# A change to a kernel

A Trainium2 kernel in raw Bass. Each change is traced through the code before it is run; then its result is given, and at the end why.

## The inputs

From the reference program:

~~~python
D_MODEL = 1024
BATCH = 1
SEQ = 256
DEPTH = 2
GRID_W = 64
CTX_LEN = 256
N_EVEN = (DEPTH + 1) // 2
N_ODD = DEPTH // 2
N_MOD = 6
FNET_GROUPS = 4
FNET_GROUP_DIM = 128
FNET_WIDTH = FNET_GROUPS * FNET_GROUP_DIM
NA_HEADS = 8
NA_HEAD_DIM = 64
NA_WIDTH = NA_HEADS * NA_HEAD_DIM
NA_KH_MAX = 8
NA_KW = 16
EVEN_IN_WIDTH = FNET_WIDTH + 3 * NA_WIDTH
EVEN_MIX_WIDTH = FNET_WIDTH + NA_WIDTH
GQA_Q_HEADS = 12
GQA_KV_HEADS = 3
GQA_HEAD_DIM = 64
GQA_Q_WIDTH = GQA_Q_HEADS * GQA_HEAD_DIM
GQA_KV_WIDTH = GQA_KV_HEADS * GQA_HEAD_DIM
Q_BLOCK = 128
ROPE_THETA = 10000.0
S5_GROUPS = 16
S5_GROUP_DIM = 16
S5_WIDTH = S5_GROUPS * S5_GROUP_DIM
S5_STATE = 64
S5_DT_MIN = 0.001
S5_DT_MAX = 0.1
ODD_IN_WIDTH = GQA_Q_WIDTH + 2 * GQA_KV_WIDTH + S5_WIDTH
ODD_MIX_WIDTH = GQA_Q_WIDTH + S5_WIDTH
D_FF_DENSE = 2816
N_EXPERTS = 8
TOP_K = 2
D_FF_EXPERT = 3584
EPS = 1e-6
NEG_INF = -1e30
kernel_name = 'hybrid_fourier_natten_gqa_s5_moe_dit'
~~~

The reference program's inputs, by name, type and shape:

~~~text
x: float32 [1, 256, 1024]
c: float32 [1, 1024]
ctx: float32 [1, 256, 1024]
c_ctx: float32 [1024]
ev_mod_w: float32 [1, 1024, 6144]
ev_mod_b: float32 [1, 6144]
ev_norm_mix: float32 [1, 1024]
ev_norm_ffn: float32 [1, 1024]
ev_w_in: float32 [1, 1024, 2048]
ev_q_gain: float32 [1, 64]
ev_k_gain: float32 [1, 64]
ev_rpb: float32 [1, 8, 15, 31]
ev_w_out: float32 [1, 1024, 1024]
ev_ffn_w1: float32 [1, 1024, 2816]
ev_ffn_w3: float32 [1, 1024, 2816]
ev_ffn_w2: float32 [1, 2816, 1024]
od_mod_w: float32 [1, 1024, 6144]
od_mod_b: float32 [1, 6144]
od_norm_mix: float32 [1, 1024]
od_norm_ffn: float32 [1, 1024]
od_w_in: float32 [1, 1024, 1408]
od_q_gain: float32 [1, 64]
od_k_gain: float32 [1, 64]
od_s5_a_re: float32 [1, 2, 16, 64]
od_s5_a_im: float32 [1, 2, 16, 64]
od_s5_log_step: float32 [1, 2, 16]
od_s5_b_re: float32 [1, 2, 16, 64, 16]
od_s5_b_im: float32 [1, 2, 16, 64, 16]
od_s5_c_re: float32 [1, 2, 16, 16, 64]
od_s5_c_im: float32 [1, 2, 16, 16, 64]
od_s5_d: float32 [1, 256]
od_s5_glu_w: float32 [1, 256, 256]
od_s5_glu_b: float32 [1, 256]
od_w_out: float32 [1, 1024, 1024]
od_router_w: float32 [1, 1024, 8]
od_router_b: float32 [1, 8]
od_exp_w1: float32 [1, 8, 1024, 3584]
od_exp_w3: float32 [1, 8, 1024, 3584]
od_exp_w2: float32 [1, 8, 3584, 1024]
~~~

## The kernel

This version passes the check below. Parts that the changes do not touch are left out, as marked.

~~~python
from contextlib import ExitStack
import numpy as np
import concourse.bass as bass
from concourse import mybir
F32 = mybir.dt.float32
F32R = mybir.dt.float32r
I32 = mybir.dt.int32
ALU = mybir.AluOpType
ACT = mybir.ActivationFunctionType
AX = mybir.AxisListType.X
P = 128
D = 1024
# ... lines 13 to 31 left out
FG = [6, 6, 6, 4]
# ... lines 33 to 61 left out
RES_FFN = 8 * len(FG)
C_ID, C_REV, C_TRI, C_ONE, C_IOTA, C_MASK, C_COS, C_SIN = 0, 128, 256, 384, 512, 640, 704, 832
# ... lines 64 to 107 left out
def build(nc, a, out):
    ctx = ExitStack()
    with ctx:
# ... lines 111 to 114 left out
        bank = [ctx.enter_context(nc.psum_tensor(f"bank{i}", [P, 512], F32)) for i in range(8)]
# ... lines 116 to 162 left out
        ident = cst[:, C_ID:C_ID + P]
# ... lines 164 to 259 left out
        qk_turned, qk_act, qk_dve = sem("qk_turned"), sem("qk_act"), sem("qk_dve")
# ... lines 261 to 269 left out
        gate_psum, gate_ready = sem("gate_psum"), sem("gate_ready")
        res_psum, res_gated, res_done = sem("res_psum"), sem("res_gated"), sem("res_done")
# ... lines 272 to 280 left out
        pad_ready, lag_psum, lag_ready, we_turned, we_act, we_dve, u_turned, ut_act, ut_dve = (
            sem("pad_ready"), sem("lag_psum"), sem("lag_ready"), sem("we_turned"), sem("we_act"), sem("we_dve"),
            sem("u_turned"), sem("ut_act"), sem("ut_dve"))
        u_act, u_dve = sem("u_act"), sem("u_dve")
        s5_e, s5_e_used, s5_prev, s5_y, y_turned, y5s_ready = (
            sem("s5_e"), sem("s5_e_used"), sem("s5_prev"), sem("s5_y"), sem("y_turned"), sem("y5s_ready"))
# ... lines 287 to 344 left out
        NORMS = [(0, M_SH1, M_SC1, 4, 0), (0, M_SH2, M_SC2, 4, 8),
                 (1, M_SH1, M_SC1, 4, 8 + RES_FFN), (1, M_SH2, M_SC2, 2, 12 + RES_FFN)]
# ... lines 347 to 378 left out
        def _(sp):
# ... lines 380 to 409 left out
                else:
                    load(S_FFN + j, a["ffn_down"][2 * what[1] + what[2]], FG[what[1]] // 2 * 512)
            for n in range(3):
                load(S_IN_O + n, a["od_in"][n], IN_COLS[n][1] * DC // 2)
            sp.wait_ge(unit_done, F_UNITS)
            for i in range(2):
                sp.wait_ge(prod_saved[i], 16 * PAIRS)
            sp.dma_start(W_ET, scr_wet).then_inc(wet_landed, 16)
            sp.dma_start(W_O, scr_wo).then_inc(wo_landed, 16)
            sp.wait_ge(rot_saved, 16)
            sp.dma_start(S[:, 4608:6656], scr_rot).then_inc(rot_landed, 16)
            load(S_IN_O + 3, a["od_in"][3], IN_COLS[3][1] * DC // 2)
            sp.wait_ge(in_copied, 12)
            for s in range(2):
                sp.dma_start(scr_u[SEQ * s:SEQ * s + SEQ, :].rearrange("(t p) c -> p t c", p=P),
                             un[:, 2 - 2 * s:4 - 2 * s, :]).then_inc(u_saved, 16)
            sp.wait_ge(u_saved, 32)
            sp.dma_start(U, scr_u.rearrange("(a b) c -> a b c", b=CHUNK)).then_inc(u_landed, 16)
            sp.wait_ge(lag_ready, 1)
            sp.dma_start(scr_lag, lag.rearrange("p h m -> p (h m)")).then_inc(lag_saved, 16)
            sp.wait_ge(lag_saved, 16)
            for b in range(CHUNK):
                src = bass.AP(scr_lag.tensor, (CHUNK - 1 - b) * S5_DIM,
                              [[480, S5_DIM], [240, 2], [480 * S5_DIM, 8], [1, CHUNK * S5_DIM]])
                sp.dma_start(s5T[16 * b:16 * b + 16, :].rearrange("p (h x m) -> p h x m", h=2, x=8),
                             src).then_inc(t_landed, 16)
            for n in range(2):
                load(S_OUT_O + n, a["od_out"][n])
            def expert_half(e, n, u, wait):
                h = (2 * S_MOE + u) % HALVES
                if wait:
                    sp.wait_ge(unit_done, F_UNITS + E_UNITS * n + u - HALVES + 1)
                    sp.sem_inc(halves_reused, 1)
                sp.dma_start(ring[:, h, :], a["experts"][bass.ds(e, 1), u]
                             .rearrange("o p n -> p (o n)")).then_inc(half_landed[h], 16)
            def expert_weights(rnd):
                for u in range(HALVES):
                    if rnd == 0:
                        sp.wait_ge(*read(S_MOE - RING + u // 2))
                    expert_half(0, NE * rnd, u, rnd > 0)
                with sp.Fori(0, NE - 1) as e:
                    for u in range(HALVES, E_UNITS):
                        expert_half(e, e + NE * rnd, u, True)
                    for u in range(HALVES):
                        expert_half(e + 1, e + 1 + NE * rnd, u, True)
                for u in range(HALVES, E_UNITS):
                    expert_half(NE - 1, NE - 1 + NE * rnd, u, True)
            expert_weights(0)
            sp.wait_ge(flag_ready, 1)
            crowded = sp.value_load(flag[0:1, 0:1], min_val=0, max_val=1)
            with sp.If(crowded > 0):
                expert_weights(1)
                sp.wait_ge(final_ready, 8)
            for k in range(2 * LAT_TILES):
                h, t = divmod(k, 2)
                sp.wait_ge(final_ready, k + 1)
                sp.dma_start(out[0, t * P:(t + 1) * P, h * 512:(h + 1) * 512],
                             X[:, t, h * 512:(h + 1) * 512]).then_inc(out_done, 16)
            sp.wait_ge(out_done, 16 * 2 * LAT_TILES)
        @block.tensor
        def _(pe):
            def modulation(s):
                wait_slot(pe, S_MOD[s])
                g = [s < hi for _, hi in MOD_GROUPS].index(True)
                lo, hi = MOD_GROUPS[g]
                o = mod_bank(g)
                at = 30 - 2 * (s - lo)
                w = slot(S_MOD[s]).rearrange("p (k n) -> p k n", k=DC)
                for i in range(2):
                    for j in range(4):
                        c = 4 * i + j
                        mm = pe.matmul(o[32 * j:32 * j + 32, :], silc[:, c, at:at + 32], w[:, c, :],
                                       start=(s == lo and i == 0), stop=(s == hi - 1 and i == 1))
                mm.then_inc(mod_psum, 1)
            def modulation_turn(g):
                pe.wait_ge(mod_row, g + 1)
                lo, hi = MOD_GROUPS[g]
                n = 2 * (hi - lo)
                o, at = mod_turn_bank(g)
                for j in range(4):
# ... lines 490 to 495 stand in the diff
                for c in range(DC):
                    k = DC * q + c
                    if k >= 4:
                        pe.wait_ge(ht_act if k % 2 == 0 else ht_dve, k // 2 - 1)
                    for t in range(tiles):
                        mm = pe.transpose(bank[k % 4 + (4 if q < 2 else 0)][:, t * P:(t + 1) * P], XN(q, t)[:, c * P:(c + 1) * P], ident)
                    mm.then_inc(xn_turned, 1)
            def wait_ht(q):
                pe.wait_ge(ht_act, DC // 2 * (q + 1))
                pe.wait_ge(ht_dve, DC // 2 * (q + 1))
            def w_in_even():
                for c in range(DC):
                    if (0, c) in UNDER_IN:
                        modulation(UNDER_IN[0, c])
                    if c % 4 == 0:
                        pe.wait_ge(win_lo, c // 4 + 1)
                    pe.wait_ge(h0_lo, c + 1)
                    w = [v.rearrange("p (k n) -> p k n", k=4)[:, c % 4, :] for v in in_half(c // 4)[2:4]]
                    for t in range(TILES):
                        h = [v[c][:, t * P:(t + 1) * P] for v in (h0r, h0l)]
                        for y, (i, k) in enumerate(PASSES):
                            mm = pe.matmul(bank[IN_BANK[t]][:, :], h[i], w[k], start=(c == 0 and y == 0),
                                           stop=(c == DC - 1 and y == 2))
                        if c == DC - 1:
                            mm.then_inc(in_psum, 1)
                    if c == 3:
                        mm.then_inc(win_used, 1)
                for j in range(4, 16):
                    n, t = divmod(j, 4)
                    if j == 12:
                        modulation_turn(1)
                    pe.wait_ge(*((in_copied, j - 3) if j < 8 else (in_normed, j - 7)))
                    for c in range(DC):
                        x = 2 * n + c // 4
                        if (j, c) in UNDER_IN:
                            modulation(UNDER_IN[j, c])
                        if t == 0 and c % 4 == 0:
                            pe.wait_ge(win_lo, x + 1)
                        w = [v.rearrange("p (k n) -> p k n", k=4)[:, c % 4, :] for v in in_half(x)[2:4]]
                        h = [v[c][:, t * P:(t + 1) * P] for v in (h0r, h0l)]
                        for y, (i, k) in enumerate(PASSES):
                            mm = pe.matmul(bank[IN_BANK[j % 4]][:, :], h[i], w[k], start=(c == 0 and y == 0),
                                           stop=(c == DC - 1 and y == 2))
                        if t == 3 and c % 4 == 3 and c < DC - 1:
                            mm.then_inc(win_used, 1)
                    mm.then_inc(in_psum, 1)
            def qk_turn_even():
                for j in range(8):
                    n, c = divmod(j, 4)
                    if j in UNDER_TURN:
                        modulation(UNDER_TURN[j])
                    if c == 0:
                        pe.wait_ge(in_normed, 4 * (n + 1))
                    if j >= 2:
                        pe.wait_ge(qk_act if j % 2 == 0 else qk_dve, j // 2)
                    for t in range(TILES):
                        mm = pe.transpose(bank[j % 2][:, t * P:(t + 1) * P],
                                          hn[:, 1 + n, t, c * P:(c + 1) * P], ident)
                    mm.then_inc(qk_turned, 1)
            def fourier():
                pe.wait_ge(in_copied, 8)
                pe.wait_ge(in_normed, 8)
                pe.wait_ge(dft_landed, 16)
                for u in range(9):
                    if u in UNDER_FOUR:
                        modulation(UNDER_FOUR[u])
                    if u < 8:
                        s, g = divmod(u, 4)
                        if u >= 2:
                            pe.wait_ge(four_t, u - 1)
                        for k in range(2):
                            mm = pe.matmul(bank[4 + u % 2][:, 0:2 * HALF_F], hn[:, 0, 2 * s + k, g * P:(g + 1) * P],
                                           dft[:, 2 * HALF_F * k:2 * HALF_F * (k + 1)], start=(k == 0), stop=(k == 1))
                        mm.then_inc(four_a, 1)
                    if u >= 1:
                        v = u - 1
                        pe.wait_ge(four_t, v + 1)
                        if v >= 2:
                            pe.wait_ge(four_o, v - 1)
                        for k in range(2):
# ... lines 576 to 579 left out
            def attention(steps, j0):
                n = len(steps)
                for r in range(n + 2):
# ... lines 583 to 596 left out
                    if 1 <= r <= n:
                        for h in range(2):
# ... lines 599 to 602 left out
                            for c in range(steps[r - 1][2] // P):
                                mm = pe.transpose(bank[3 + i % 2][:, c * P:(c + 1) * P],
                                                  prob[:, i % 3, c * P:(c + 1) * P], ident)
# ... lines 606 to 622 left out
            def gate_row(q, x):
# ... lines 624 to 626 left out
                if k >= 1:
                    pe.wait_ge(gate_ready, k)
                else:
                    pe.wait_ge(four_o, 8)
                for j in range(4):
                    c = m + 4 * half + j
                    mm = pe.matmul(bank[7][:, j * P:(j + 1) * P], mod[layer][:, c, s:s + 1].to_broadcast([P, P]), ident,
                                   start=True, stop=True)
                mm.then_inc(gate_psum, 1)
            def w_out(slot0, tiles, oTv, r0, gate):
                for b in range(2 * tiles):
                    t, half = divmod(b, 2)
                    if t == 0:
                        wait_slot(pe, slot0 + half)
                    w = slot(slot0 + half).rearrange("p (k n) -> p k n", k=DC)
                    if slot0 == S_OUT_E and b == 3:
                        pe.wait_ge(mod_ready, 1)
                    if b >= 4:
                        pe.wait_ge(res_gated, r0 + b - 3)
                    for c in range(DC):
                        mm = pe.matmul(bank[3 + b % 4][:, :], oTv[:, c, t * P:(t + 1) * P],
                                       w[:, c, :], start=(c == 0), stop=(c == DC - 1))
                    mm.then_inc(res_psum, 1)
                    if b < tiles and gate == 0:
                        gate_row(gate, b)
                    if b == 0 and gate == 2:
                        gate_row(3, 1)
            def dense_swiglu(r0):
                for u, what in enumerate(F_ORDER):
                    pe.wait_ge(split_lo, u + 1)
                    if what[0] == "up":
                        n, m = what[1:]
                        w = [part(i, 2 * S_FFN + u).rearrange("p (k n) -> p k n", k=DC) for i in range(2)]
                        if n:
                            pe.wait_ge(up_silu if m == 0 else g_full, 2 * n)
                        if n in (6 // 2, 12 // 2, 18 // 2):
                            pe.wait_ge(res_gated, r0 + 8 * (n // 3) - 2 + 2 * m)
                        if u == 0:
                            for c in range(DC):
                                pe.wait_ge(ht_lo, c + 1)
                                for f in range(2):
                                    for x, (i, j) in enumerate(PASSES):
                                        mm = pe.matmul(bank[f][:, :], w[i][:, c, f * P:(f + 1) * P],
                                                       hTr[:, j, c, :], start=(c == 0 and x == 0),
                                                       stop=(c == DC - 1 and x == 2))
                        for f in range(2) if u else ():
                            for c in range(DC):
                                for x, (i, j) in enumerate(PASSES):
                                    mm = pe.matmul(bank[2 * m + f][:, :], w[i][:, c, f * P:(f + 1) * P],
                                                   hTr[:, j, c, :], start=(c == 0 and x == 0),
                                                   stop=(c == DC - 1 and x == 2))
                    else:
                        q, d, kh = what[1:]
                        k0, ks = sum(FG[:q]), FG[q] // 2
                        w = [part(i, 2 * S_FFN + u, ks * 512).rearrange("p (k n) -> p k n", k=ks) for i in range(2)]
                        if d == 1:
                            if kh == 1:
                                continue
                            pe.wait_ge(split_lo, u + 2)
                            pe.wait_ge(g_full, k0 + FG[q])
                            both = [[part(i, 2 * S_FFN + u + x, ks * 512).rearrange("p (k n) -> p k n", k=ks)
                                     for x in range(2)] for i in range(2)]
                            for t in range(TILES):
                                for c in range(FG[q]):
                                    for x, (i, j) in enumerate(PASSES):
                                        mm = pe.matmul(bank[t][:, :], gTr[:, i, c, t * P:(t + 1) * P],
                                                       both[j][c // ks][:, c % ks, :],
                                                       start=(c == 0 and x == 0), stop=(c == FG[q] - 1 and x == 2))
                                mm.then_inc(*((down_tile, 1) if t < TILES - 1 else (unit_done, 2)))
                            continue
                        if kh == 0:
                            pe.wait_ge(*((res_gated, r0 + 8 * q - 4) if q else (gate_ready, 8)))
                        for k in range(ks):
                            c = ks * kh + k
                            pe.wait_ge(g_lo, k0 + c + 1)
                            for t in range(TILES):
                                for x, (i, j) in enumerate(PASSES):
                                    mm = pe.matmul(bank[t + 4][:, :], gTr[:, i, c, t * P:(t + 1) * P], w[j][:, k, :],
                                                   start=(c == 0 and x == 0), stop=(c == FG[q] - 1 and x == 2))
                    mm.then_inc(unit_done, 1)
                    if u < 4:
                        gate_row(1, u)
            pe.wait_ge(cond_ready, 1)
            pe.wait_ge(cst_landed, 16)
            for s in range(4):
                modulation(s)
# ... lines 713 to 718 stand in the diff
            pe.wait_ge(qk_act, 4)
            pe.wait_ge(qk_dve, 4)
            attention(EVEN_STEPS, 0)
# ... lines 722 to 727 stand in the diff
                wait_ht(2)
                for i, (n, t) in enumerate(IN_JOBS):
                    if t == 0:
                        wait_slot(pe, S_IN_O + n)
                    if i >= 4:
                        pe.wait_ge(*((in_copied, i + 5) if i < 8 else (in_normed, i + 1)))
                    w_ = IN_COLS[n][1]
                    h = 2 * ((S_IN_O + n) % RING)
                    w = ring[:, h:h + 2, 0:DC // 2 * w_].rearrange("p h (k n) -> p h k n", n=w_)
                    for c in range(DC):
                        mm = pe.matmul(bank[4 + i % 4][:, 0:w_], hT[:, c, t * P:(t + 1) * P], w[:, c // 4, c % 4, :],
                                       start=(c == 0), stop=(c == DC - 1))
                    mm.then_inc(in_psum, 1)
                    s5_between(i)
            def turn_odd():
                pe.wait_ge(lag_ready, 1)
                pe.wait_ge(s5_e_used, 2)
                for jj in range(6):
                    j = 8 + jj
# ... lines 747 to 752 stand in the diff
                        o = bank[j % 2][:, t * P:(t + 1) * P]
                        if jj < 3:
                            mm = pe.transpose(o, qn[:, t % 2, (2 * jj + t // 2) * P:(2 * jj + t // 2 + 1) * P], ident)
                        else:
                            mm = pe.transpose(o, kn[:, t, jj - 3, :, :].rearrange("p b d -> p (b d)"), ident)
                    mm.then_inc(qk_turned, 1)
            def turn_inputs(ks):
                if ks[0] == 0:
                    pe.wait_ge(wet_landed, 16)
                for k in ks:
                    if k >= 2:
                        pe.wait_ge(we_dve if k % 2 == 0 else we_act, k // 2)
                    for x in range(4):
                        mm = pe.transpose(bank[2 + k % 2][:, x * P:(x + 1) * P], w_et(2 * k + x // 2, x % 2), ident)
                    mm.then_inc(we_turned, 1)
            def turn_chunks():
                for g in range(S5_GROUPS):
                    if g % 8 == 0:
                        pe.wait_ge(u_act if g == 0 else u_dve, 1)
                    mm = pe.transpose(bank[g // 8][:, 64 * (g % 8):64 * (g % 8) + 64], U2[:, g, :], ident[0:64, 0:64])
                    if g % 8 == 7:
                        mm.then_inc(u_turned, 1)
            def lags():
                pe.wait_ge(s5_e_used, 1)
                pe.wait_ge(pad_ready, 1)
                pe.wait_ge(wo_landed, 16)
                for j in range(PAIRS):
                    o = bank[0][32 * (j % 4):32 * (j % 4) + 32, 240 * (j // 4):240 * (j // 4) + 240]
                    f, r = j, PAIRS + j
                    every = slice(0, P)
                    pe.matmul(o[:, 0:128], pad[:, 0, r, :], w_o(r, 0, 1, every), start=True, stop=False)
                    pe.matmul(o[:, 0:128], pad[:, 1, r, :], w_o(r, 1, 1, every), start=False, stop=False)
                    pe.matmul(o[:, 112:128], pad[:, 0, f, :], w_o(f, 0, 0, every)[:, 0:16], start=False, stop=False)
                    pe.matmul(o[:, 128:240], pad[:, 0, f, :], w_o(f, 0, 0, every)[:, 16:128], start=False, stop=False)
                    mm = pe.matmul(o[:, 112:240], pad[:, 1, f, :], w_o(f, 1, 0, every), start=False, stop=True)
                mm.then_inc(lag_psum, 1)
            def s5_local(d):
                if d == 0:
                    pe.wait_ge(ut_act, 2)
                    pe.wait_ge(ut_dve, 2)
                for j in range(PAIRS):
                    for i in range(2):
                        for c in range(2):
                            mm = pe.matmul(bank[2 * d + c][64 * i:64 * i + 64, 64 * j:64 * j + 64],
                                           W_E[:, PAIRS * d + j, c, 64 * i:64 * i + 64], UT[d][:, 2 * j + i, :],
                                           start=True, stop=True)
                mm.then_inc(s5_e, 1)
            def s5_between(i):
                if 3 <= i < 6:
                    turn_inputs((range(0, 4), range(4, 6), range(6, 8))[i - 3])
                if i == 6:
                    pe.wait_ge(we_act, 4)
                    pe.wait_ge(we_dve, 4)
                    turn_chunks()
                if i == 7:
                    s5_local(0)
                if i == 8:
                    s5_local(1)
                if i == 9:
                    lags()
            def s5_out(q):
                if q == 0:
                    pe.wait_ge(t_landed, 16 * CHUNK)
                    pe.wait_ge(s5_prev, 2)
                half = slice(64 * (q % 2), 64 * (q % 2) + 64)
                for x in range(5):
                    for j in range(4):
                        g = 4 * j + q
                        o = bank[6 + q % 2][32 * j:32 * j + 32, 128 * (q // 2):128 * (q // 2) + 128]
                        if x == 0:
                            mm = pe.matmul(o, UT[0][:, g, 32:64], s5T[:, 128 * g:128 * g + 128], start=True, stop=False)
                        else:
                            d, c = divmod(x - 1, 2)
                            u = PAIRS * d + g // 2
                            mm = pe.matmul(o, Sp[half, c, u, :], w_o(u, c, 1 - d, half), start=False, stop=(x == 4))
                if q == 3:
                    mm.then_inc(s5_y, 1)
            def s5_turn():
                pe.wait_ge(y5_gelu, 1)
                for b in range(CHUNK):
                    for h in range(2):
                        mm = pe.matmul(bank[7][64 * h:64 * h + 64, 64 * b:64 * b + 64],
                                       gel[:, 64 * b:64 * b + 64],
                                       ident.rearrange("p (l h a) -> p l h a", l=2, h=2)[:, :, h, :],
                                       start=True, stop=True)
                mm.then_inc(y_turned, 1)
            def glu():
                pe.wait_ge(glu_landed, 16)
                pe.wait_ge(y5s_ready, 1)
                for m in range(2):
                    for k in range(2):
                        mm = pe.matmul(bank[6][:, m * SEQ:(m + 1) * SEQ], gluw[:, k, m * P:(m + 1) * P], y5s[:, k, :],
                                       start=(k == 0), stop=(k == 1))
                mm.then_inc(glu_psum, 1)
            def s5_step(r):
                if 7 <= r < 9:
                    s5_out(2 * r - 14)
                    s5_out(2 * r - 13)
                if r == 9:
                    s5_turn()
                if r == 10:
# ... lines 854 to 861 stand in the diff
            pe.wait_ge(in_copied, 16)
            attention(ODD_STEPS, ATTN_E)
# ... lines 864 to 869 stand in the diff
                for c in range(DC):
# ... lines 871 to 876 stand in the diff
            both = s5v[:, R_SEL:R_CUM + 1, :]
            for o, n, parts in ((0, 8, [(tri, sel, 0)]), (8, 8, [(one, sel, 0), (tri, sel, 1)]),
                                (16, 16, [(one, both, 0), (one, both, 1)])):
                for k, (m, x, t) in enumerate(parts):
                    mm = pe.matmul(bank[3][:, o:o + n], m, x[:, :, 8 * t:8 * t + 8], start=(k == 0),
# ... lines 882 to 888 stand in the diff
                    for c in range(DC):
                        for k, x in enumerate((xn_hi[:, t, c * P:(c + 1) * P], xn_lo[t][:, c, :])):
                            mm = pe.matmul(bank[c][:, :], x, place[:, t, :], start=(t == 0 and k == 0),
                                           stop=(t == 1 and k == 1))
                        if t == 1:
                            mm.then_inc(xt_psum, 1)
            def turn_hidden(n, m):
                pe.wait_ge(e_gated, 2 + W13_SLOTS * n + m + 1)
                pe.wait_ge(heT_lo, W13_SLOTS * n + m + 1)
                for j in range(2):
                    mm = pe.transpose(bank[2 + m % 2][:, j * P:(j + 1) * P], he[:, m % 2, j * P:(j + 1) * P], ident)
                mm.then_inc(e_turned, 1)
            def expert(e, rnd):
                n = e + NE * rnd
                g = F_UNITS + E_UNITS * n
                pe.wait_ge(xe_lo, n + 1)
                for u in range(E_UNITS):
                    pe.wait_ge(split_lo, g + u + 1)
                    w = [part(i, 2 * S_MOE + u) for i in range(2)]
                    if u < 2 * W13_SLOTS:
                        m, kh = divmod(u, 2)
                        if kh == 0:
                            pe.wait_ge(e_gated, W13_SLOTS * n + m + 1)
                        for k in range(4):
                            for x, (i, j) in enumerate(PASSES):
                                mm = pe.matmul(bank[m % 2][:, :], xer[:, i, 4 * kh + k, :],
                                               w[j][:, 512 * k:512 * k + 512],
                                               start=(kh == 0 and k == 0 and x == 0),
                                               stop=(kh == 1 and k == 3 and x == 2))
                        mm.then_inc(unit_done, 1)
                        if kh == 1 and m >= 1:
                            turn_hidden(n, m - 1)
                    else:
                        v = u - 2 * W13_SLOTS
                        pe.wait_ge(heT_lo, 2 + W13_SLOTS * n + v + 1)
                        for k in range(2):
                            c = 2 * v + k
                            for h in range(2):
                                for x, (i, j) in enumerate(PASSES):
                                    mm = pe.matmul(bank[4 + h][:, :], heTr[:, i, c, :],
                                                   w[j][:, D * k + 512 * h:D * k + 512 * h + 512],
                                                   start=(c == 0 and x == 0), stop=(c == EC - 1 and x == 2))
                        mm.then_inc(unit_done, 1)
                        if v == 0:
                            turn_hidden(n, W13_SLOTS - 1)
                    if u in SCATTER_AT:
                        scatter(n + rnd, SCATTER_AT.index(u))
            def scatter(i, h):
                if h == 0:
                    pe.wait_ge(gte_ready, i + 1)
                pe.wait_ge(y_lo, 2 * i + h + 1)
                for t in range(2):
                    k = 2 * h + t
                    pe.wait_ge(e_added, 4 * i + k + 2)
                    for j in range(2):
                        mm = pe.matmul(bank[6 + k % 2][:, :], gTe[:, t * P:(t + 1) * P],
                                       yer[:, j, h * 512:(h + 1) * 512], start=(j == 0), stop=(j == 1))
                    mm.then_inc(e_scatter, 1)
            def experts(rnd):
                if rnd == 0:
                    place_tokens()
                pe.wait_ge(pick_ready, rnd + 1)
                for g in range(4):
                    if rnd == 0:
                        pe.wait_ge((xt_act, xt_dve)[g % 2], g // 2 + 1)
                    for j in range(2):
                        for t in range(2):
                            mm = pe.transpose(bank[g][:, (2 * j + t) * P:(2 * j + t + 1) * P],
                                              pick[:, t, 2 * g + j, :], ident)
                    mm.then_inc(pick_turned, 1)
                pe.wait_ge(gta_act, 2 * (rnd + 1))
                pe.wait_ge(gta_dve, 2 * (rnd + 1))
                with pe.Fori(0, NE) as e:
                    expert(e, rnd)
                for h in range(2):
                    scatter(NE + (NE + 1) * rnd, h)
            experts(0)
            pe.wait_ge(flag_ready, 1)
            crowded = pe.value_load(flag[0:1, 0:1], min_val=0, max_val=1)
            with pe.If(crowded > 0):
                experts(1)
        @block.scalar
        def _(act):
# ... lines 972 to 1019 left out
            def split_in(x):
                h, w, hi, _ = in_half(x)
# ... lines 1022 to 1118 left out
            def gate_row(q, x):
                s, half = divmod(x, 2)
                k = 2 * sum(GATES[i][2] for i in range(q)) + x
                if 0 < q < 3 and x == 0:
                    act.wait_ge(res_gated, [0, 8, 8 + RES_FFN][q])
# ... lines 1124 to 1129 left out
                act.activation(g[:, half * 512:(half + 1) * 512], bank[7][:, :], ACT.Copy).then_inc(gate_ready, 1)
# ... lines 1131 to 1287 left out
        def _(dve):
# ... lines 1289 to 1350 left out
            def gated_sum(half_tiles, r0, banks, buf, gate, wait):
                for k, (half, t) in enumerate(half_tiles):
                    r = r0 + k
                    dve.wait_ge(gate_ready, wait + (2 * (t // 2) + half + 1 if buf is tmp else 0))
                    if buf is tmp:
                        dve.wait_ge(res_psum, (r if r < 8 else r - RES_FFN) + 1)
                    if r >= 2:
                        dve.wait_ge(res_done, r - 1)
                    dve.tensor_tensor(buf[:, r % 2, :], bank[banks[k]][:, :],
                                      gate[:, t // 2, half * 512:(half + 1) * 512], ALU.mult).then_inc(res_gated, 1)
# ... lines 1361 to 1374 left out
            def split_in(x):
                _, w, hi, lo = in_half(x)
# ... lines 1377 to 1408 left out
            for j in range(1, 8, 2):
                dve.wait_ge(qk_turned, j + 1)
                dve.tensor_scalar(hT[:, j, :], bank[1][:, :], vec[:, V_HCOL + j // 4:V_HCOL + j // 4 + 1], None,
                                  ALU.mult).then_inc(qk_dve, 1)
# ... lines 1413 to 1423 left out
            def attention(steps, j0, oTv, c0):
                n = len(steps)
                for r in range(n + 2):
                    if r < n:
                        keys, _, p, s, t = steps[r][2:7]
# ... lines 1429 to 1510 left out
            def s5_piece(d, x):
# ... lines 1512 to 1517 left out
                if x == 0:
# ... lines 1519 to 1525 left out
                    dve.sem_inc(s5_e_used, 1)
# ... lines 1527 to 1547 left out
            def s5_between(i):
# ... lines 1549 to 1566 left out
                if i == 10:
# ... lines 1568 to 1575 left out
                    dve.sem_inc(lag_ready, 1)
# ... lines 1577 to 1592 left out
            for j in range(9, 14, 2):
                dve.wait_ge(qk_turned, j + 1)
                jj = j - 8
                dve.tensor_copy(HT[:, 512 * jj:512 * jj + 512], bank[1][:, :]).then_inc(qk_dve, 1)
# ... lines 1597 to 1609 left out
            gated_sum(halves2[:1], 8 + RES_FFN, [3], tmp, G, 8)
            split_unit(0, 0)
            gated_sum(halves2[1:2], 9 + RES_FFN, [4], tmp, G, 8)
            split_unit(0, 1)
            gated_sum(halves2[2:3], 10 + RES_FFN, [5], tmp, G, 8)
            normed_tile(3, 0)
            gated_sum(halves2[3:], 11 + RES_FFN, [6], tmp, G, 8)
# ... lines 1617 to 1787 left out
        def _(pool):
# ... lines 1789 to 1793 left out
            def residual(half_tiles, r0, buf):
                for k, (half, t) in enumerate(half_tiles):
                    r = r0 + k
                    pool.wait_ge(res_gated, r + 1)
# ... lines 1798 to 1841 left out
            for _ in range(8):
# ... lines 1843 to 1964 left out
            residual([(half, t) for t in range(2) for half in range(2)], 8 + RES_FFN, tmp)
# ... lines 1966 to 2038 left out
    arrays.update(ev_mod=strips(f["ev_mod_w"][0]), ev_in=strips(f["ev_w_in"][0]), od_mod=strips(f["od_mod_w"][0]),
                  ev_out=strips(f["ev_w_out"][0]), od_out=strips(f["od_w_out"][0]),
                  od_in=slots(f["od_w_in"][0], IN_COLS))
# ... lines 2042 to 2066 left out
~~~

## The check

Each version is built for the chip and then run in the instruction-level simulator with its race detector on. The run must end, and the outputs must be finite and agree with the reference within bounds. A version can fail by a data race, a semaphore race, a deadlock, NaN or inf, wrong values, a read of memory that it has not written, or a refusal by the build. The simulator fills memory that was never written with NaN and refuses most reads of bytes that still belong to an earlier tile. The race detector takes semaphore waits and drains, with what follows from them, as order. Queue order serves between TensorE's matmuls and transposes, except in the row-tile case below; on another engine it does not order a compute instruction's write after an earlier compute instruction's read, whatever the distance. It also counts as data races, when nothing orders them, two engines on one PSUM bank and 32-partition quadrant, reads included; two matmuls from different row tiles of one tiling mode into one bank and quadrant; and two Pool instructions in which different Q7 cores both read or both write the same 16 partitions, the cores being counted from each operand's start partition. A wait on an engine's compute instruction covers its earlier compute instructions. Most reads of SBUF or PSUM bytes last written under another tensor's name are refused, padding included.

## Change 1, to the kernel above

~~~diff
--- before.py
+++ after.py
@@ -490,6 +490,9 @@
                     mm = pe.matmul(o[:, at + n * j:at + n * j + n], mod_rows(g)[:, j * P:(j + 1) * P], fold[:, 0:n],
                                    start=True, stop=True)
                 mm.then_inc(mod_turned, 1)
+            def keep_busy(n, b=7):
+                for _ in range(n):
+                    pe.matmul(bank[b][:, 0:P], ident, ident, start=True, stop=True)
             def norm_turn(q):
                 tiles = NORMS[q][3]
                 pe.wait_ge(xn_ready, sum(NORMS[i][3] for i in range(q + 1)))
@@ -713,6 +716,7 @@
                 if s == 1:
                     norm_turn(0)
             modulation_turn(0)
+            keep_busy(18)
             w_in_even()
             qk_turn_even()
             fourier()
@@ -722,6 +726,8 @@
             pe.wait_ge(o_ready, len(EVEN_STEPS))
             pe.wait_ge(four_o, 8)
             w_out(S_OUT_E, 4, oT, 0, 0)
+            pe.wait_ge(gate_ready, 2)
+            keep_busy(15)
             norm_turn(1)
             dense_swiglu(8)
             def w_in_odd():
@@ -747,6 +753,8 @@
                     if jj == 0:
                         pe.wait_ge(head_ready, 4)
                     if jj == 3:
+                        pe.wait_ge(qk_dve, 5)
+                        keep_busy(4, 1)
                         pe.wait_ge(head_ready, 8)
                     pe.wait_ge(qk_act if j % 2 == 0 else qk_dve, j // 2)
                     for t in range(4):
@@ -854,8 +862,13 @@
                     glu()
                 if 10 <= r < 13:
                     gate_row(2 + r // 12, r % 2)
+            pe.wait_ge(gate_ready, 8)
+            keep_busy(17)
             norm_turn(2)
             w_in_odd()
+            pe.wait_ge(lag_ready, 1)
+            pe.wait_ge(s5_e_used, 2)
+            keep_busy(9, 0)
             turn_odd()
             pe.wait_ge(qk_act, 7)
             pe.wait_ge(qk_dve, 7)
@@ -864,6 +877,8 @@
             pe.wait_ge(ssm_ready, 1)
             pe.wait_ge(o_ready, len(EVEN_STEPS) + len(ODD_STEPS))
             w_out(S_OUT_O, 2, oTo, 8 + RES_FFN, 2)
+            pe.wait_ge(gate_ready, 12)
+            keep_busy(15)
             norm_turn(3)
             wait_ht(3)
             for t in range(2):
@@ -871,6 +886,7 @@
                     mm = pe.matmul(bank[2][:, 8 * t:8 * t + 8], hT[:, c, t * P:(t + 1) * P],
                                    vec[:, V_RW + 8 * c:V_RW + 8 * c + 8], start=(c == 0), stop=(c == DC - 1))
             mm.then_inc(logits, 1)
+            keep_busy(8)
             pe.wait_ge(sel_ready, 1)
             tri, one = cst[:, C_TRI:C_TRI + P], cst[:, C_ONE:C_ONE + P]
             sel = s5v[:, R_SEL:R_SEL + 1, :]
@@ -882,7 +898,7 @@
                                    stop=(k == len(parts) - 1))
             mm.then_inc(ranks, 1)
             def place_tokens():
-                pe.wait_ge(gate_ready, 12)
+                keep_busy(7)
                 pe.wait_ge(xn_los, 2)
                 for t in range(2):
                     pe.wait_ge(place_ready, t + 1)
~~~

### Trace

1. The hunks, in order.
- Hunk 1 defines `keep_busy(n, b=7)`: n matmuls of `ident` by `ident` into `bank[b][:, 0:P]`, all 128 partitions, `start=True`, no increment and no wait.
- Hunk 2: `keep_busy(18)` on bank 7 between `modulation_turn(0)` and `w_in_even()`.
- Hunk 3: after the even `w_out`, `pe.wait_ge(gate_ready, 2)` and `keep_busy(15)` on bank 7, ahead of `norm_turn(1)`.
- Hunk 4: in `turn_odd` at jj == 3, a wait on `qk_dve` 5 and `keep_busy(4, 1)` on bank 1.
- Hunk 5: `gate_ready` 8 and `keep_busy(17)` on bank 7 before `norm_turn(2)`; `lag_ready` 1, `s5_e_used` 2 and `keep_busy(9, 0)` on bank 0 before `turn_odd()`.
- Hunk 6: `gate_ready` 12 and `keep_busy(15)` on bank 7 before `norm_turn(3)`.
- Hunk 7: `keep_busy(8)` on bank 7 after the logits.
- Hunk 8: in `place_tokens`, the `gate_ready` 12 wait gives way to `keep_busy(7)` on bank 7.

2. Operand legality. `ident` is `cst[:, C_ID:C_ID + P]`, 128 by 128, and is awaited by `pe.wait_ge(cst_landed, 16)` ahead of the first use. The output is 128 fp32 columns, 512 bytes, within one 2 KiB bank. The Trainium skill's PSUM page says a `start` matmul clears the written-bits of the whole bank on the quadrants it touches. A filler is harmless only if no accumulation group is open in that bank, no result in the filler's columns is still to be read, and every other engine's access to the bank is ordered before or after it. The values are finite. What decides each site is who last used the bank.

3. Hunk 2, bank 7. `norm_turn(0)` writes `bank[k % 4 + 4]`, so k = 3 and k = 7 land in bank 7. At k = 7 the wait is `ht_dve` >= 2, which covers the copy of k = 3 but not that of k = 7. Is the copy of k = 7 finished before the 18 fillers? Between them stand `modulation(2)`, `modulation(3)` and the `mod_row` wait in `modulation_turn(0)`. The engine that raises `mod_row`, its place after the copies, and the values of `mod_bank` and `mod_turn_bank` are in lines left out. This site stays undecided.

4. Hunk 3: count the gate rows. In the even `w_out`, tiles = 4 and gate = 0, so `if b < tiles and gate == 0: gate_row(gate, b)` runs for b = 0, 1, 2, 3. Four rows go into bank 7, each raising `gate_psum`. ACT copies `bank[7][:, :]` out for each and raises `gate_ready`, which reaches 4 after the last. As a check, the dense part adds `gate_row(1, u)` for u < 4, giving 8, the number in `(gate_ready, 8)`. Steps r = 10, 11, 12 and the odd `w_out` add four more, giving 12, the number in the old `place_tokens` wait. The count of four for gate 0 is consistent.

5. Which of these does PE already know about? ACT's formula gives k = x for q = 0, and the PE `gate_row` has `if k >= 1: pe.wait_ge(gate_ready, k)`. Its own definition of k is left out, but the same numbering fits the totals. Row 1 waits 1, row 2 waits 2, row 3 waits 3. After row 3 is written PE has `gate_ready` >= 3 and the copy of row 3 is outstanding. The new `pe.wait_ge(gate_ready, 2)` is thus already met and adds no order.

6. Could the later part of `w_out` cover the fourth copy? For b = 4 to 7 the wait is `res_gated` >= r0 + b - 3, so with r0 = 0 it is 1, 2, 3, 4. At b = 7 it covers gated sums r = 0 to 3. In `gated_sum` the gate wait is `wait + (2 * (t // 2) + half + 1)`. The PE order `t, half = divmod(b, 2)` makes r = 0..3 tiles 0 and 1, for which the term is 1, 2, 1, 2. Only r = 5 and 7 (t = 2 and 3, half 1) need 4, and PE does not wait for those here. The call's own `wait` argument is left out; gate 0 starts from zero rows, so zero is the fitting base. `mod_ready`, awaited at b == 3, precedes row 3 itself, so it cannot cover that row's copy.

7. What ordered bank 7 before the change? The next writer was `norm_turn(1)`, which uses banks 4 to 7. It first waits `xn_ready` >= 8, the sum of the first two NORMS tile counts. Normed tiles need the residual, which needs all eight gated sums, and these need `gate_ready` 4. The fillers are placed ahead of that wait, so they lose its cover.

8. Consequence at this site. ACT's Copy of row 3 reads all 512 columns and all partitions of bank 7. The 15 fillers write columns 0 to 127 of that bank in every quadrant. No semaphore orders the fourth copy before them. The 32 matmuls of b = 4 to 7 put time between the two, but time is not order. This is a PE write against an ACT read on one bank and quadrant, and on the same bytes.

9. Hunk 4. Bank 1 holds j = 9 before jj == 3 (j = 11). DVE raises `qk_dve` for j = 1, 3, 5, 7 and then 9, so 5 means that j = 9 was copied. Closed by `pe.wait_ge(qk_dve, 5)`.

10. Hunk 5, bank 0. `lags()` writes bank 0 and its readers end at `dve.sem_inc(lag_ready, 1)`. The two new waits repeat those that `turn_odd` begins with before its own bank 0 write, so the fillers stand behind the same cover.

11. Hunk 5, bank 7. `gate_ready` 8 covers the gate rows. But the dense "down" units with d = 0 also write `bank[t + 4]`, so t = 3 is bank 7, and the gated sums read it afterwards. For q = 3, PE waits only for `res_gated` r0 + 20 before writing; the d = 1 units after it show no `res_gated` wait. Cover for those last reads came from `xn_ready` in `norm_turn(2)`, which is now behind the fillers. `split_lo` might give order, but its producers are left out. This is a second possible race of the same kind.

12. Hunks 6 to 8. The last bank 7 row is `gate_row(3, 1)` at b == 0 of the odd `w_out`, making 12, so `gate_ready` 12 covers every gate copy. The odd `w_out` uses banks 3 to 6, and `norm_turn(3)` uses banks 0 to 3. Bank 7 is then free for the fillers of hunks 7 and 8, and the removed wait has only moved earlier on the same queue. Whether ACT makes copy 12 before its work for `norm_turn(3)` is in lines left out; that bears on a hang, later than hunk 3.

13. Weighing. The fault of step 8 does not depend on a schedule: the fourth gate copy and the fillers are unordered in every run, because the wait asks for 2 where four copies are due. Step 11 is a possible second of the same kind, and step 3 is undecided. A detector that takes semaphores as order should report a bank 7 conflict between the PE fillers and ACT's gate copy. Forecast: a data race.

Verdict before the run: it fails with a data race (chance of passing: 6 in 100).

### Result

The version failed with a data race.

~~~text
PsumBankConflict: PSUM bank conflict (core 0): PE WRITE(bank7) and the earlier DVE READ(bank7) both use PSUM bank 7, partitions 0-31, and nothing orders them: the earlier instruction is DVE instruction #357 and engine PE is only synchronized with DVE instructions through #353.
Prior Instruction I-9900 : DVE TensorTensor wait:S[res_done]>=34 out=[dt.float32@tmpf_set+512:[[1024, 128], [1, 512]]] in=[dt.float32@bank7_set:[[512, 128], [1, 512]], dt.float32@GF_set+1024:[[2048, 128], [1, 512]]] op=AluOpType.mult  update:S[res_gated]++1
Current Instruction I-4333 :  PE Matmult wait:S[gate_ready]>=8 out=[dt.float32@bank7_set:[[512, 128], [1, 128]]] in=[dt.float32@cst_set:[[1008, 128], [1, 128]], dt.float32@cst_set:[[1008, 128], [1, 128]]] start_tensor_calc=True stop_tensor_calc=True tile_size=(128, 128) tile_position=(0, 0) 
~~~

## Trying a fix

Step 11 found it: `res_done` >= 34 gives r = 35, tile 3's half-0 sum from bank 7, raising `res_gated` to 36; `gate_ready` >= 8 marks the `keep_busy(17)` fillers. They need `res_gated` 36. Step 8's printed wait is short likewise: 2 becomes 4.

~~~diff
--- before.py
+++ after.py
@@ -727,5 +727,5 @@
             pe.wait_ge(four_o, 8)
             w_out(S_OUT_E, 4, oT, 0, 0)
-            pe.wait_ge(gate_ready, 2)
+            pe.wait_ge(gate_ready, 4)
             keep_busy(15)
             norm_turn(1)
@@ -864,4 +864,5 @@
                     gate_row(2 + r // 12, r % 2)
             pe.wait_ge(gate_ready, 8)
+            pe.wait_ge(res_gated, 4 + RES_FFN)
             keep_busy(17)
             norm_turn(2)
~~~

`RES_FFN` is 32, so the new wait asks for 36, the increment of the named read; later dense sums use banks 0 to 3. Both awaited counts are needed by the following `norm_turn` anyway, so a hang is unlikely. Later increments are ordered behind the counted ones. The remaining risk is another bank 7 reader in left-out lines, or a fault at a later filler that this one hid. Chance of passing: 85 in 100.

The patched version passed the check.

The run confirms that `res_gated` 36 closes the reported race; all 17 fillers stay, and they only give up overlap with sums up to r = 35. That cures the fault. "Step 8's printed wait is short likewise" was a guess at left-out lines: the first message names fillers later in PE's queue and no conflict there. No run tests the change of 2 to 4 alone, and it is likely order not needed. The patched version was not run on a chip.

## Why change 1 failed

The rule comes from the message and the Trainium skill's PSUM page: two engines on one bank and quadrant need an order. That page reports a hardware error and wrong data, so a chip is exposed too (not run).

Before the change, `norm_turn(2)` waited `xn_ready` 12 before bank 7 was written again; those tiles likely depend on the sums. PE's highest printed `res_gated` wait, 32 at n = 9, m = 1, fell short.

The trace in hindsight. The race was forecast by a wrong leading cause; the true one stands in step 11 as "a second possible race of the same kind".

Step 8, "No semaphore orders the fourth copy before them", and step 13, "unordered in every run", claim more than the printed lines show. The reported conflict is at another site, later in PE's queue, and its reader is a DVE gated sum and not, as step 13 expected, ACT's gate copy. Step 6 assumed the gated sums' call order and `wait` argument, which are not printed; whatever covers the fourth copy would be in left-out lines.

Step 11 recounts right: r0 + 20 is 28; it omits the stronger up-unit wait, still short of what is needed. The pass also settles step 3's doubt and step 12's for the simulator.

To carry over. When filler matmuls are moved ahead of a wait, list every other engine's last access to that PSUM bank, and check that a wait still ahead of the fillers covers it, by that access's own increment or by one that is ordered after it.
